# A change to a kernel

A Trainium2 kernel in raw Bass. Each change is traced through the code before it is run; then its result is given, and at the end why.

## The inputs

From the reference program:

~~~python
D_MODEL = 1024
BATCH = 1
SEQ = 256
DEPTH = 2
N_MIXERS = 2
N_MLA_LAYERS = (DEPTH + 1) // 2
N_DIFF_LAYERS = DEPTH // 2
MLA_NOPE = 128
MLA_ROPE = 64
MLA_V = 128
MLA_HEADS = D_MODEL // MLA_V
MLA_Q_LORA = 384
MLA_KV_LORA = 256
MLA_ROPE_THETA = 10000.0
DIFF_HEAD_DIM = 64
DIFF_HEADS = D_MODEL // (2 * DIFF_HEAD_DIM)
DIFF_ROT_DIM = DIFF_HEAD_DIM // 4
ROPE_THETA = 500000.0
D_FF = 4 * D_MODEL
Q_BLOCK = 128
DEEPNORM_ALPHA = (2 * DEPTH) ** 0.25
DEEPNORM_BETA = (8 * DEPTH) ** -0.25
LN_EPS = 1e-5
RMS_EPS = 1e-6
N_MEM = 256
D_MIX = D_MODEL
XA_HEADS = 4
XA_HEAD_DIM = D_MODEL // 16
D_XA = XA_HEADS * XA_HEAD_DIM
D_TOK = D_MIX - D_XA
CONV_WIDTH = 3
ML_HEADS = 4
ML_HEAD_DIM = D_TOK // ML_HEADS
ML_CHUNK = 64
QK_CONV_WIDTH = 4
D_FF_2 = 256 * int(math.ceil(8 * D_MODEL / 3 / 256))
DEEPNORM_ALPHA_2 = (2.0 * DEPTH) ** 0.25
DEEPNORM_BETA_2 = (8.0 * DEPTH) ** -0.25
N_CONV_LAYERS = (DEPTH + 1) // 2
N_MLSTM_LAYERS = DEPTH // 2
D_IN_CONV = 3 * D_TOK + D_XA
def setup_inputs(seed=0):
    out = dict(first_inputs(seed))
    for name, value in second_inputs(seed + 1).items():
        if name != "x":
            out[name + "_2"] = value
    return out
def setup_inputs(seed=0):
    import zlib
    import numpy as np
    out = dict(_drawn_inputs(seed))
    spreads = {}
    factors = {'mla_q_norm': 8.0,
     'mla_kv_norm': 8.0,
     'diff_lambda_q1': 2.986,
     'diff_lambda_q2': 8.0,
     'diff_subln': 8.0,
     'head_norm_g_2': 8.0}
    for name, (base, spread) in spreads.items():
        noise = np.random.default_rng([zlib.crc32(name.encode()), seed]).standard_normal(out[name].shape)
        drawn = base * np.exp(spread * noise) if base else spread * noise
        out[name] = __import__('jax').numpy.asarray(drawn.astype(out[name].dtype))
    for name, factor in factors.items():
        out[name] = (out[name] * factor).astype(out[name].dtype)
    return out
~~~

## The kernel

This version passes the check below. Parts that the changes do not touch are left out, as marked.

~~~python
import math
from contextlib import ExitStack
import numpy as np
import concourse.bass as bass
from concourse import mybir
F32 = mybir.dt.float32
F32R = mybir.dt.float32r
I32 = mybir.dt.int32
ALU = mybir.AluOpType
ACT = mybir.ActivationFunctionType
AX = mybir.AxisListType
P = 128
SLOTS = 6
RING = 4
# ... lines 15 to 22 left out
        self.index, self.src, self.dims = index, src, dims
        self.slot, self.use = index % SLOTS, index // SLOTS + 1
# ... lines 25 to 27 left out
def build(nc, a, out):
    S, D = a["x"].shape[1:]
    TT = S // P
    KC = D // P
# ... lines 32 to 35 left out
    KVL = a["mla_kv_norm"].shape[1]
    ROPE = a["mla_w_dkv"].shape[2] - KVL
# ... lines 38 to 51 left out
    N_LN = 10
# ... lines 53 to 56 left out
    with ctx:
        def sb(name, shape, dt=F32):
            return ctx.enter_context(nc.sbuf_tensor(name, shape, dt))
        def sem(name):
            return ctx.enter_context(nc.semaphore(name))
# ... lines 62 to 66 left out
        xt2 = sb("xt2", [P, 2, KC, S], F32R)
# ... lines 68 to 70 left out
        xthi, xtlo = xt2[:, 0], xt2[:, 1]
# ... lines 72 to 93 left out
        ps = ctx.enter_context(nc.psum_tensor("ps", [P, 8, 512], F32))
        class Arena:
            def __init__(self, base=0):
                self.at = base
            def take(self, *shape):
# ... lines 99 to 105 left out
                return v.rearrange(f"p ({' '.join(names)}) -> p {' '.join(names)}",
                                   **{n_: s_ for n_, s_ in zip(names[1:], shape[1:])})
        def layer_norm_params(n):
            if n < 4:
                kind = ("mix", "ffn")[n % 2]
                return [a[f"ln_{kind}_{w}"][n // 2] for w in "gb"]
            return [a[f"ln_{w}_2"][(n - 4) // 3, (n - 4) % 3] for w in "gb"]
        rows = []
        rows.append(("q_norm", a["mla_q_norm"][0].rearrange("(c p) -> c p", p=P)))
        rows.append(("kv_norm", a["mla_kv_norm"][0].rearrange("(c p) -> c p", p=P)))
        rows.append(("subln", a["diff_subln"]))
        rows.append(("conv_w", a["conv_w_2"][0].rearrange("w (c p) -> (w c) p", p=P)))
        rows.append(("qk_conv_w", a["qk_conv_w_2"][0].rearrange("w (c p) -> (w c) p", p=P)))
        COL, row_dmas, at = {}, [], 0
        for name, src in rows:
            COL[name] = at
            n, done = src.shape[0], 0
            while done < n:
                k = min(n - done, P - at % P)
                row_dmas.append((at // P, at % P, src[done:done + k], k))
# ... lines 126 to 135 left out
        def units(srcs):
            got = []
            for src, dims in srcs:
                u = Unit(len(order), src, dims)
                filled[u.slot] += 16 * u.dmas
                u.loaded = filled[u.slot]
                order.append(u)
                got.append(u)
# ... lines 144 to 150 left out
        TAIL = 3
        class FFN:
            def __init__(self, k, up, gate, down):
                self.k, self.gated = k, gate is not None
                self.steps = up.shape[1] // (2 * P)
                cols = {"U": up, "G": gate}
                lag = 1 if self.gated else RING - 1
                self.seq = []
                for s in range(self.steps):
                    self.seq += [("G", s), ("U", s)] if self.gated else [("U", s)]
                    if lag <= s < self.steps - TAIL + lag:
                        self.seq.append(("D", s - lag))
                self.seq += [("D", s) for s in range(self.steps - TAIL, self.steps)]
                assert len(self.seq) == len(set(self.seq)) == self.steps * (3 if self.gated else 2)
                got = units([by_rows(down, D, 2)[s] if kind == "D" else
                             by_cols(cols[kind], [2 * P * s])[0] for kind, s in self.seq])
                self.unit = dict(zip(self.seq, got))
                self.head = got[:2]
                self.tail = got[-TAIL:]
# ... lines 170 to 179 left out
        def ffn(up, gate, down):
            ffns.append(FFN(len(ffns), up, gate, down))
        ffn(a["ffn_w_up"][0], None, a["ffn_w_down"][0])
        qkv = a["diff_w_qkv"][0].rearrange("(c p) n -> p c n", p=P)
        diff_u = units([(qkv[:, c:c + 2, g * D:(g + 1) * D], (2, D))
                        for g in range(2) for c in range(0, KC, 2)]
# ... lines 186 to 202 left out
        ml_u = units([([(0, DTOK, wmv[:, c:c + 2, 2 * DTOK:3 * DTOK]),
                        (DTOK, DTOK + 2 * MH, wmv[:, c:c + 2, 4 * DTOK:4 * DTOK + 2 * MH])],
                       (2, DTOK + 2 * MH)) for c in range(0, KC, 2)]
                     + by_cols(wm, [4 * DTOK + 2 * MH], DXA)
                     + by_cols(wm, [2 * P * (i + k * TC // 2) for i in range(TC // 2) for k in range(2)])
                     + [(wmv[:, c:c + 2, 3 * DTOK:4 * DTOK], (2, DTOK)) for c in range(0, KC, 2)]
# ... lines 209 to 213 left out
        w_done = [sem(f"w_done{s}") for s in range(SLOTS)]
# ... lines 215 to 219 left out
        def load(sp, u):
            if u.use > 1:
                sp.wait_ge(w_done[u.slot], u.use - 1)
            if type(u.src) is list:
                for lo, hi, src in u.src:
                    sp.dma_start(slot_view(raw, u)[:, :, lo:hi], src).then_inc(w_loaded[u.slot], 16)
            elif u.dmas == 1:
                sp.dma_start(slot_view(raw, u), u.src).then_inc(w_loaded[u.slot], 16)
            else:
                for c in range(u.dmas):
                    sp.dma_start(slot_view(raw, u)[:, c], u.src[:, c]).then_inc(w_loaded[u.slot], 16)
        def split_hi(act, u):
            act.wait_ge(w_loaded[u.slot], u.loaded)
            nc.scalar.activation(whi[:, u.slot, 0:u.size], raw[:, u.slot, 0:u.size],
                                 ACT.Copy).then_inc(w_hi[u.slot], 1)
# ... lines 235 to 239 left out
        def split_half(dve, u, k):
            dve.wait_ge(w_hi[u.slot], u.use)
            half = slice(k * u.size // 2, (k + 1) * u.size // 2)
# ... lines 243 to 245 left out
        def wait_split(pe, u):
            pe.wait_ge(w_lo[u.slot], 2 * u.use)
        def wait_done(eng, u):
            eng.wait_ge(w_done[u.slot], u.use)
        class Splitter:
            def __init__(self, eng, split):
                self.eng, self.split, self.n = eng, split, 0
            def to(self, i):
                while self.n <= min(i, len(order) - 1):
                    self.split(self.eng, order[self.n])
                    self.n += 1
            def after(self, u, ahead=AHEAD):
                self.to(u.index + ahead)
            def half(self, u, k):
                assert self.n == u.index
# ... lines 261 to 271 left out
        par_t = sem("par_t")
        par_c = sem("par_c")
        rope_ang = sem("rope_ang")
        rope_sin = sem("rope_sin")
        acc_bank = sem("acc_bank")
        ln_x = sem("ln_x")
        ln_t = sem("ln_t")
        x_hi = sem("x_hi")
        x_lo = sem("x_lo")
# ... lines 281 to 286 stand in the diff
        f_lo = sem("f_lo")
        out_done = sem("out_done")
        block = ctx.enter_context(nc.Block())
        class Chain:
            def __init__(self, eng, s):
                self.eng, self.s, self.n = eng, s, 0
            def __call__(self, ins):
                self.n += 1
                ins.then_inc(self.s, 1)
# ... lines 296 to 299 left out
        def rsqrt(link, y, v, k):
            t = nt[:, 0, 0:k]
            link(nc.vector.tensor_scalar(y.bitcast(I32), v.bitcast(I32), -0.5, RSQRT_SEED,
                                         ALU.mult, ALU.add))
            for _ in range(3):
# ... lines 305 to 307 left out
                link(nc.vector.scalar_tensor_tensor(out=y, in0=t, scalar=1.5, in1=y,
                                                    op0=ALU.add, op1=ALU.mult))
        def product(out_, w, xs, first, last):
            (wh, wlow), (xh, xl) = w, xs
            m = None
            for n, (p, q) in enumerate(((wh, xh), (wh, xl), (wlow, xh))):
                m = nc.tensor.matmul(out_, p, q, start=first and n == 0, stop=last and n == 2,
                                     skip_group_check=True)
            return m
        def w_parts(u, *ix):
            return tuple(slot_view(t, u)[(slice(None), *ix)] for t in (whi, wlo))
        def t_parts(pair, c, lo=0, n=S):
            return tuple(t[:, c, lo:lo + n] for t in pair)
        xt, yt = (xthi, xtlo), (ythi, ytlo)
        def columns_product(pe, u, c0, outs, act_pair=xt, width=P, off=0, kc=KC):
            for j, o in enumerate(outs):
                for c in range(kc):
# ... lines 325 to 330 stand in the diff
                            first and (c, k) == chunks[0], last and (c, k) == chunks[-1])
            return m
        def acc_piece(u, t, n, pair, chunk0, first, last):
            return rows_product(u, ps[:, 2 * t + n, :], t, [(chunk0 + c, c) for c in range(2)],
                                n * 512, n * 512 + 512, first, last, pair)
        def T(o, i, n=P):
            return nc.tensor.transpose(o, i, ident[0:i.shape[0], 0:i.shape[0]])
        def tchunk(c, lo=0, n=S):
            return ps[:, 4 + c // 2, (c % 2) * S + lo:(c % 2) * S + lo + n]
        def pair(t, b):
            return t[:, 2 * b:2 * b + 2, :].rearrange("p a b -> p (a b)")
        HC = KC // 2
# ... lines 343 to 350 left out
        def ln_turn(pe, n, t, h):
            if n >= 0:
                pe.wait_ge(ln_x, 4 * n + 2 * t + h + 1)
            for c in range(HC):
                k = h * HC + c
                m = T(ps[:, turn_bank(n, t, h), c * P:(c + 1) * P], x[:, t, k * P:(k + 1) * P])
            m.then_inc(ln_t, 1)
        def ln_high(act, n, t, h):
            act.wait_ge(ln_t, turned(n, t, h))
            nc.scalar.activation(half_x(xthi, t, h), turn_view(n, t, h), ACT.Copy).then_inc(x_hi, 1)
        def ln_low(dve, n, t, h):
            dve.wait_ge(x_hi, turned(n, t, h))
            nc.vector.tensor_tensor(half_x(xtlo, t, h), turn_view(n, t, h),
                                    half_x(xthi, t, h).bitcast(F32), ALU.subtract).then_inc(x_lo, 1)
        def wait_x(pe, n, t, h):
            pe.wait_ge(x_lo, turned(n, t, h))
        def ln_residual(dve, link, n, t, j, last_unit):
# ... lines 368 to 371 left out
            half = slice(j * 512, j * 512 + 512)
            link(nc.vector.scalar_tensor_tensor(
                out=res[:, t, half], in0=x[:, t, half], scalar=ALPHA,
                in1=ps[:, 2 * t + j, :], op0=ALU.mult, op1=ALU.add))
            link.mark(nc.vector.bn_stats(stats[:, 2 * t + j, :], res[:, t, half]))
        def ln_normal(dve, link, n, t):
# ... lines 378 to 383 left out
            link.mark(nc.vector.tensor_scalar(w, mv[:, t, 1:2], LN_EPS, -0.5, ALU.add, ALU.mult))
            dve.wait_ge(link.s, link.n - 1)
            link(nc.vector.tensor_scalar(y.bitcast(I32), v.bitcast(I32), -0.5, RSQRT_SEED,
                                         ALU.mult, ALU.add))
            for _ in range(3):
                link(nc.vector.scalar_tensor_tensor(out=k, in0=y, scalar=w, in1=y, op0=ALU.mult,
                                                    op1=ALU.mult))
                link(nc.vector.scalar_tensor_tensor(out=y, in0=k, scalar=1.5, in1=y,
                                                    op0=ALU.add, op1=ALU.mult))
            if t == 0:
                dve.wait_ge(gb_loaded, 32 * (n + 1))
            for h in range(2):
                half = slice(h * 512, h * 512 + 512)
                link(nc.vector.scalar_tensor_tensor(
                    out=res[:, t, half], in0=res[:, t, half], scalar=mv[:, t, 0:1],
                    in1=gb[:, 0, half], op0=ALU.subtract, op1=ALU.mult))
                nc.vector.scalar_tensor_tensor(
                    out=x[:, t, half], in0=res[:, t, half], scalar=y, in1=gb[:, 1, half],
                    op0=ALU.mult, op1=ALU.add).then_inc(ln_x, 1)
        def ln_gpsimd(pool, n):
            pool.wait_ge(ln_x, 4 * (n + 1))
            load_gb(pool, n + 1)
        def load_gb(pool, n):
# ... lines 407 to 431 stand in the diff
            ln_residual(dve, link, n, 0, 0, last_unit)
            ln_residual(dve, link, n, 0, 1, last_unit)
            ln_normal(dve, link, n, 0)
            ln_residual(dve, link, n, 1, 0, last_unit)
            if n < N_LN - 1:
                ln_low(dve, n, 0, 0)
                ln_low(dve, n, 0, 1)
            ln_residual(dve, link, n, 1, 1, last_unit)
            ln_normal(dve, link, n, 1)
            if n < N_LN - 1:
                ln_low(dve, n, 1, 0)
                ln_low(dve, n, 1, 1)
        def tail_scalar(act, n, split, upto):
            split.to(upto)
            for t in range(TT if n < N_LN - 1 else 0):
# ... lines 447 to 449 left out
        def head_tensor(pe, n, head, banks, between):
            k = HEAD_OF[n]
            every = [(c, c) for c in range(KC)]
            for t in range(TT):
                wait_x(pe, n, t, 0)
                for i, u in enumerate(head):
# ... lines 456 to 461 left out
                    elif t == 0:
                        rows_product(u, o, t, every[:6], 0, S, True, False)
                        ln_turn(pe, n, 1, 0)
# ... lines 465 to 467 left out
                    if t == 1:
                        m.then_inc(w_done[u.slot], 1)
                if t == 0:
                    m.then_inc(hd_made, 1)
                    ln_turn(pe, n, 1, 1)
# ... lines 473 to 479 left out
            m.then_inc(hd_turned, 1)
        def head_scalar(act, n, head, split):
            k = HEAD_OF[n]
            for t in range(TT):
                if t == 0:
                    act.wait_ge(hd_made, k + 1)
                else:
                    wait_done(act, head[1])
# ... lines 488 to 494 stand in the diff
            HEAD_OF[n_] = len(HEAD_OF)
        FFN_LN = (0, 2, 3, 5, 6, 8)
        def h_part(s, part):
# ... lines 498 to 522 stand in the diff
            for kind, s in body[1:]:
                if kind != "D":
                    up(kind, s)
                    continue
                u = f.unit[kind, s]
                wait_split(pe, u)
# ... lines 529 to 553 stand in the diff
                nc.scalar.activation(h_part(s, 0), f_view(1), ACT.Copy).then_inc(f_hi, 1)
                split.to(min(f.unit["U", s].index + 4, f.tail[0].index + 4))
# ... lines 556 to 575 stand in the diff
                                        ALU.subtract).then_inc(f_lo, 1)
                split.to(min(f.unit["U", s].index + (2 + TAIL if f.gated and s == f.steps - 2 else 4),
                             f.tail[0].index + 3))
            tail_vector(dve, link, n + 1, split, f.tail[-1], f.tail[0].index + 4)
        class Attention:
            def __init__(self, name, heads, maps, causal, scale, mem, banks=None):
                self.name, self.heads, self.maps, self.causal, self.scale = \
                    name, heads, maps, causal, scale
                self.banks = banks or ((0, maps), (4, 5), (6, 7))
                self.depth = [len(b) for b in self.banks]
                self.width = 3 * P if causal else 4 * P
                self.rows = ((0, P), (P, 3 * P)) if causal else ((0, 2 * P), (2 * P, 4 * P))
                self.blocks = [(0, 0, 0), (1, 1, P), (1, 0, 2 * P)] if causal else \
                    [(0, 0, 0), (0, 1, P), (1, 0, 2 * P), (1, 1, 3 * P)]
                self.place = {(0, 0): 0, (1, 0): P, (1, 1): 2 * P} if causal else \
# ... lines 591 to 599 left out
                self.summed = sem(f"{name}_summed")
            def bank(self, kind, h):
                return self.banks[kind][h % self.depth[kind]]
            def s_bank(self, h, m):
                return ps[:, self.bank(0, h) + m, 0:self.width]
            def t_bank(self, h):
                return self.bank(1, h)
            def o_bank(self, h):
                return ps[:, self.bank(2, h), :]
# ... lines 609 to 613 left out
            def tensor_step(self, pe, i, score, result, read, count0=0):
# ... lines 615 to 620 left out
                if 0 <= h < self.heads:
# ... lines 622 to 624 left out
                    for q, k, c in self.blocks:
                        to = self.place[q, k]
                        last = T(ps[:, self.t_bank(h), to:to + P], self.p[:, h % 2, 0, c:c + P])
                    last.then_inc(self.turned, 1)
                h = i - 3
                if 0 <= h < self.heads:
# ... lines 631 to 633 left out
                    result(h, self.pt[:, h % 2, :], self.o_bank(h)).then_inc(self.summed, 1)
# ... lines 635 to 639 left out
            def vector_step(self, dve, link, i, normalise, read=None):
                if i < self.heads:
                    dve.wait_ge(self.scored, i + 1)
                    maps = ps[:, self.bank(0, i):self.bank(0, i) + self.maps, :]
                    if self.causal:
                        d = maps[:, :, 0:2 * P].rearrange("p m (a b) -> p m a b", b=P)
                        tri = masks[:, 0:1, :].rearrange("p (m a) b -> p m a b", m=1)
                        link(nc.vector.tensor_tensor(
                            d, d, tri.broadcast_to([P, self.maps, 2, P]), ALU.add))
                    top = self.m_at(i)[:, 0:2 * self.maps].rearrange("p (m t) -> p m t", t=2)
                    for t, (lo, hi) in enumerate(self.rows):
# ... lines 651 to 669 left out
            def scalar_step(self, act, i, read):
                if i < self.heads:
# ... lines 672 to 674 left out
                    for m in range(self.maps):
                        for t, (lo, hi) in enumerate(self.rows):
# ... lines 677 to 681 left out
                if 0 <= h < self.heads:
                    act.wait_ge(self.turned, h + 1)
                    if h >= 2:
                        act.wait_ge(self.summed, h - 1)
                    nc.scalar.activation(self.pt[:, h % 2, :], ps[:, self.t_bank(h), 0:self.width],
                                         ACT.Copy).then_inc(self.copied, 1)
                h = i - 3
                if 0 <= h < self.heads:
                    act.wait_ge(self.summed, h + 1)
                    read(h, self.o_bank(h))
        def scale_rows(link, h, p, r, rows_, done):
            for t, (lo, hi) in enumerate(rows_):
# ... lines 694 to 725 left out
        def mla_tensor(pe):
# ... lines 727 to 734 left out
            for group, bank0 in ((dq, 0), (dkv, 2)):
                for j, u in enumerate(group):
                    wait_split(pe, u)
                    for t in range(TT):
                        for c in range(4):
                            if c == 0 and bank0 == 0:
                                wait_x(pe, -1, t, j)
                            m = product(ps[:, bank0 + t, 0:u.dims[1]],
                                        t_parts(xt, 4 * j + c, t * P, P), w_parts(u, c),
                                        4 * j + c == 0, 4 * j + c == KC - 1)
                    m.then_inc(w_done[u.slot], 1)
# ... lines 746 to 752 left out
            for t in range(TT):
                for c in range(QC):
                    m = product(ps[:, t, :], t_parts(xt, c, t * P, P),
                                tuple(w.rearrange("p a b -> p (a b)") for w in w_parts(qp, c)),
                                c == 0, c == QC - 1)
            m.then_inc(w_done[qp.slot], 1)
            pe.wait_ge(par_c, 2)
            turn_latents(range(QC, LC), TT)
            for u, bank in ((qn0, 2), (qn1, 4)):
                wait_split(pe, u)
                for h in range(4):
                    for c in range(QC):
                        m = product(ps[:, bank + h // 2, (h % 2) * S:(h % 2) * S + S],
                                    w_parts(u, c, h), t_parts(xt, c), c == 0, c == QC - 1)
                m.then_inc(w_done[u.slot], 1)
# ... lines 768 to 770 left out
            for h in range(H1):
                if h == 4:
                    pe.wait_ge(m_copied, 2)
                bank = (6 if h < 4 else 2) + (h % 4) // 2
# ... lines 775 to 777 left out
            m.then_inc(w_done[kn.slot], 1)
            def values(t, n):
# ... lines 780 to 784 left out
                if (t, n) == (1, 1):
                    m.then_inc(w_done[v.slot], 1)
# ... lines 787 to 800 left out
            def score(h, banks):
                bank, = banks
# ... lines 803 to 811 left out
            def result(h, pt, o_):
# ... lines 813 to 815 left out
                nc.tensor.matmul(o_[:, 0:S], mla_v[:, 0, vs], pt[:, 0:S], start=True, stop=False,
                                 skip_group_check=True)
                return nc.tensor.matmul(o_[:, P:S], mla_v[:, 1, vs], pt[:, 2 * P:3 * P],
                                        start=False, stop=True, skip_group_check=True)
            def ready(k):
                pe.wait_ge(m_ylo, 2 * k + 2)
# ... lines 822 to 833 left out
        def y_hi(act, signal, c, src):
            nc.scalar.activation(ythi[:, c, :], src, ACT.Copy).then_inc(signal, 1)
# ... lines 836 to 839 left out
        def mla_scalar(act, link, split):
            dq, dkv, (qp, qn0, qn1, kn, v), o = mla_u[0:2], mla_u[2:4], mla_u[4:9], mla_u[9:]
            def latent_highs(chunks):
                for i in chunks:
                    act.wait_ge(m_turned, (1, 1, 2, 3, 3, 4)[i])
                    if i == LC - 1:
                        nc.scalar.activation(mla_kp, latent_bank(i), ACT.Copy).then_inc(m_hi, 1)
# ... lines 847 to 876 left out
            for j in range(2):
                for k in range(2):
                    r = slice(ROPE * k, ROPE * k + ROPE)
                    nc.scalar.activation(
                        mla_qp.rearrange("p (i k) s -> p i k s", k=2)[r, 2 * j:2 * j + 2, k, :],
                        ps[r, 6 + j, :].rearrange("p (i s) -> p i s", s=S),
                        ACT.Copy, scale=mla_att.scale).then_inc(m_copied, 1)
# ... lines 884 to 898 left out
        def mla_vector(dve, link, split):
# ... lines 900 to 922 left out
            for t in range(TT):
                link.mark(nc.vector.tensor_scalar(latent[:, t, QL:QL + KVL], ps[:, 2 + t, 0:KVL],
                                                  rs[:, 2 + t:3 + t], None, ALU.mult))
                src = ps[:, 2 + t, KVL:KVL + ROPE].rearrange("p (a b) -> p a b", a=1)
# ... lines 927 to 935 left out
            for t in range(TT):
                src = ps[:, t, :].rearrange("p (h e) -> p h e", e=ROPE)
# ... lines 938 to 970 left out
        def mem_scalar_t(act, b):
            act.wait_ge(mem_t, b + 1)
            nc.scalar.activation(pair(ythi, b), ps[:, 4 + b, :], ACT.Copy).then_inc(mem_hi, 1)
# ... lines 974 to 977 left out
        def mem_tensor(pe, i, j):
# ... lines 979 to 986 left out
            if j == 1:
                m.then_inc(w_done[u.slot], 1)
        def mem_scalar(act, i):
            wait_done(act, mem_u[i])
            nc.scalar.activation(kvm[:, i // 2, i % 2, :], ps[:, i % 2, :], ACT.Copy).then_inc(mem_c, 1)
# ... lines 992 to 1016 left out
        def diff_tensor(pe):
# ... lines 1018 to 1022 left out
            for t in range(TT):
                wait_x(pe, 1, t, 0)
                for j in range(2):
# ... lines 1026 to 1030 left out
                    if t == 1:
                        m.then_inc(w_done[q[j].slot], 1)
# ... lines 1033 to 1036 left out
            for j in range(2, 4):
# ... lines 1038 to 1042 left out
                m.then_inc(w_done[q[j].slot], 1)
# ... lines 1044 to 1046 left out
            def project_all(group, bank0, before_last):
                for j, u in enumerate(group):
# ... lines 1049 to 1054 left out
                    m.then_inc(w_done[u.slot], 1)
# ... lines 1056 to 1064 left out
            def values(g, t):
# ... lines 1066 to 1074 left out
                if t == 1:
                    m.then_inc(w_done[u.slot], 1)
# ... lines 1077 to 1088 left out
            def score(h, banks):
                if h < 2:
                    pe.wait_ge(d_tc, 6 + 2 * h)
                for q_, k_, lo in ((0, 0, 0), (1, 1, P), (1, 0, 2 * P)):
                    for m_, bank in enumerate(banks):
                        r = slice(DH * m_, DH * m_ + DH)
                        m = nc.tensor.matmul(bank[:, lo:lo + P], d_q[r, h, q_ * P:q_ * P + P],
                                             d_k[r, h, k_ * P:k_ * P + P], start=True, stop=True,
                                             skip_group_check=True)
                return m
            def result(h, pt, o_):
                pe.wait_ge(d_vc, h // 2 + 1)
                vs = slice(h * P, (h + 1) * P)
                nc.tensor.matmul(o_[:, 0:P], pt[:, 0:P], d_v[:, 0, vs], start=True, stop=True,
                                 skip_group_check=True)
# ... lines 1104 to 1124 left out
            def ready(k):
                pe.wait_ge(d_ylo, k + 1)
                if k == 0:
                    pe.wait_ge(mem_c, 3)
                if k == 3:
                    pe.wait_ge(mem_c, 4)
            tail_tensor(pe, 2, o, ready, lambda k: (xt, 2 * k), True)
        def diff_scalar(act, link, split):
# ... lines 1133 to 1140 left out
            for n, group in enumerate((q, k)):
# ... lines 1142 to 1149 left out
                for t in range(TT):
                    nc.scalar.activation(
                        d_toks[n][:, t, :], ps[:, 4 * n + 2 * t:4 * n + 2 * t + 2, :].rearrange(
                            "p a b -> p (a b)"), ACT.Copy).then_inc(d_copied, 1)
                split.after(group[-1], 4 + 2 * n)
            def value_copy(g):
                wait_done(act, v[g])
                nc.scalar.activation(
                    d_v[:, :, g * S:(g + 1) * S],
                    ps[:, g % 2, :].rearrange("p (t e) -> p t e", e=S), ACT.Copy).then_inc(d_vc, 1)
# ... lines 1160 to 1163 left out
            def read(h, o_):
# ... lines 1165 to 1170 left out
                nc.scalar.activation(
                    d_o[:, :, h * P:(h + 1) * P], o_[:, 0:2 * P].rearrange("p (t e) -> p t e", e=P),
                    ACT.Copy).then_inc(d_oc, 1)
# ... lines 1174 to 1192 left out
        def diff_vector(dve, link, split):
            q, k, v, o = (diff_u[4 * g:4 * g + 4] for g in range(4))
            for n, group in enumerate((q, k)):
# ... lines 1196 to 1201 left out
                for t in range(TT):
                    dve.wait_ge(d_copied, TT * n + t + 1)
                    tok = d_toks[n][:, t, :].rearrange("p (h e) -> p h e", e=DH)[:, :, 0:ROT]
                    src = d_src[:, t]
# ... lines 1206 to 1246 left out
        def cross(name, layer, xq, mem, ylo, count0, banks=None):
# ... lines 1248 to 1253 left out
            def score(h, banks):
                bank, = banks
                for t in range(TT):
                    m = nc.tensor.matmul(bank[:, t * S:(t + 1) * S],
                                         xq[rows_of(h), h // 2, t * P:(t + 1) * P],
                                         keys[rows_of(h), h // 2, :], start=True, stop=True,
                                         skip_group_check=True)
                return m
            def result(h, pt, o_):
                for t in range(TT):
                    m = nc.tensor.matmul(o_[rows_of(h), 0:S], vals[:, t, h * XD:(h + 1) * XD],
                                         pt[:, t * S:(t + 1) * S], start=t == 0, stop=t == TT - 1,
                                         skip_group_check=True)
                return m
            def read_hi(h, o_):
                nc.scalar.activation(ythi[rows_of(h), TC + h // 2, :], o_[rows_of(h), 0:S],
                                     ACT.Copy).then_inc(yhi, 1)
# ... lines 1271 to 1306 left out
        def conv_tensor(pe):
            o = conv_u[3 * TRI + 1:]
            def features(i, g):
# ... lines 1310 to 1313 left out
                columns_product(pe, u, 0, [ps[:, c_bank(g), j * S:(j + 1) * S] for j in range(2)]) \
                    .then_inc(w_done[u.slot], 1)
# ... lines 1316 to 1323 left out
            def ready(k):
                if k == 2:
                    pe.wait_ge(c_xlo, XH)
                else:
                    pe.wait_ge(c_ylo, (2, 4, 0, 6)[k])
            tail_tensor(pe, 5, o, ready, lambda k: (yt, 2 * C_WO[k]), True)
        def conv_scalar(act, link, split):
            def high(i):
                act.wait_ge(c_tok, i + 1)
                for j in range(2):
                    nc.scalar.activation(ythi[:, 2 * i + j, :], c_y[:, i % 2, j, :],
                                         ACT.Copy).then_inc(c_yhi, 1)
            def gate(i):
# ... lines 1337 to 1340 left out
                nc.scalar.activation(c_c[:, i % 2].rearrange("p a b -> p (a b)"),
                                     ps[:, c_bank(0), :], ACT.Copy).then_inc(c_copied, 1)
# ... lines 1343 to 1476 left out
        def ml_tensor(pe):
# ... lines 1478 to 1483 left out
            def qk_unit(j, halves=(0, 1)):
# ... lines 1485 to 1493 left out
                if 1 in halves:
                    m.then_inc(w_done[u.slot], 1)
# ... lines 1496 to 1509 left out
            def maxima(h):
# ... lines 1511 to 1514 left out
                nc.tensor.matmul(mask_bank(h), sel[:, h, :], rowt[:, 3, :], start=True,
                                 stop=True, skip_group_check=True).then_inc(L["l_mb"], 1)
            def score(h):
# ... lines 1518 to 1522 left out
                pieces = head_rows(h)
# ... lines 1524 to 1529 left out
            def numerator(h):
# ... lines 1531 to 1540 left out
                nc.tensor.matmul(b[:, 0:n1], sc[:, 0:P], l_v[:, 0, h, :], start=True, stop=True,
                                 skip_group_check=True)
                nc.tensor.matmul(b[:, n1:2 * n1], sc[:, P:S], l_v[:, 0, h, :], start=True,
                                 stop=False, skip_group_check=True)
                nc.tensor.matmul(b[:, n1:2 * n1], sc[:, S:3 * P], l_v[:, 1, h, :], start=False,
                                 stop=True, skip_group_check=True).then_inc(L["l_num"], 1)
            for t in range(TT):
                wait_x(pe, 7, t, 0)
                for j in range(2):
                    wait_split(pe, VG[j])
                    m = token_pieces(VG[j], j, t)
                    if t == 1:
                        m.then_inc(w_done[VG[j].slot], 1)
# ... lines 1554 to 1556 left out
            for j in range(2, 4):
# ... lines 1558 to 1561 left out
                m.then_inc(w_done[VG[j].slot], 1)
            wait_split(pe, XQ)
            columns_product(pe, XQ, 0, [ps[:, qk_bank(1), n * S:(n + 1) * S] for n in range(2)]) \
                .then_inc(w_done[XQ.slot], 1)
# ... lines 1566 to 1592 left out
            for j, u in enumerate(OU):
# ... lines 1594 to 1604 left out
                m.then_inc(w_done[u.slot], 1)
# ... lines 1606 to 1611 left out
            for t in range(TT):
# ... lines 1613 to 1615 left out
                if t == 1:
                    m.then_inc(w_done[WO[0].slot], 1)
# ... lines 1618 to 1621 left out
            tail_tensor(pe, 8, WO[1:], lambda k: pe.wait_ge(L["l_ylo"], 1), lambda k: (yt, 2 * k), False,
                        lambda: pe.wait_ge(L["l_ylo"], TT))
        def ml_scalar(act, link, split):
# ... lines 1625 to 1648 left out
            for t in range(TT):
                nc.scalar.activation(
                    l_v[:, t, :, 0:MD],
                    ps[:, 2 * t:2 * t + 2, :].rearrange("p a b -> p (a b)")[:, 0:DTOK].rearrange(
                        "p (h e) -> p h e", e=MD), ACT.Copy).then_inc(L["l_vc"], 1)
# ... lines 1654 to 1713 left out
        def ml_vector(dve, link, split):
# ... lines 1715 to 1729 left out
            def gate(j):
# ... lines 1731 to 1734 left out
                nc.vector.scalar_tensor_tensor(out=q, in0=q, scalar=1.0,
                                               in1=l_s[:, j % 2].rearrange("p a b -> p (a b)"),
                                               op0=ALU.add, op1=ALU.mult).then_inc(L["l_qkd"], 1)
            def masked(h):
# ... lines 1739 to 1743 left out
                nc.vector.tensor_tensor(w_[:, S:3 * P], mask_bank(h)[:, P:S], mtril[:, 0:P],
                                        ALU.add).then_inc(L["l_ed"], 1)
# ... lines 1746 to 1795 left out
            a_, b_, m_ = rowt[:, 0, :], rowt[:, 1, :], rowt[:, 3, :]
            link(nc.vector.tensor_tensor_scan(rowt[:, 2, :], ones[0:MH, :], b_, 0.0,
                                              op0=ALU.mult, op1=ALU.add))
            nc.vector.tensor_tensor(a_, a_, rowt[:, 2, :], ALU.subtract).then_inc(L["l_row"], 1)
# ... lines 1800 to 1803 left out
            nc.vector.tensor_tensor(rowt[:, 2, :], rowt[:, 2, :], m_, ALU.add).then_inc(L["l_row"], 1)
# ... lines 1805 to 1912 left out
        def start_loads(sp):
            for k, r, src, n in row_dmas:
                sp.dma_start(par_rows[r:r + n, k, :], src).then_inc(row_loaded, 16)
# ... lines 1916 to 1949 left out
        def start_vector(dve, link, split):
# ... lines 1951 to 1958 left out
            nc.vector.tensor_reduce(out=lam_e[:, :], in_=lam_t[:, :, :], axis=AX.X,
                                    op=ALU.add).then_inc(lam_s, 1)
# ... lines 1961 to 2009 left out
        def _(sp):
# ... lines 2011 to 2015 left out
            for t in range(TT):
                for h in range(2):
                    sp.wait_ge(ln_x, 4 * (N_LN - 1) + 2 * t + h + 1)
# ... lines 2019 to 2022 left out
        def _(pool):
            start_gpsimd(pool)
            pool.wait_ge(m_ylo, KC)
# ... lines 2026 to 2073 left out
def kernel(**inputs):
# ... lines 2075 to 2079 left out
    for name in INPUTS:
        v = np.ascontiguousarray(inputs[name])
        arrays[f"in_{name}"] = v
        aps[name] = nc.dram_tensor(f"in_{name}", v.shape, mybir.dt.from_np(v.dtype),
                                   kind="ExternalInput").ap()
# ... lines 2085 to 2088 left out
~~~

## The check

Each version is built for the chip and then run in the instruction-level simulator with its race detector on. The run must end, and the outputs must be finite and agree with the reference within bounds. A version can fail by a data race, a semaphore race, a deadlock, NaN or inf, wrong values, a read of memory that it has not written, or a refusal by the build. The simulator fills memory that was never written with NaN and refuses most reads of bytes that still belong to an earlier tile.

## Change 1, to the kernel above

~~~diff
--- before.py
+++ after.py
@@ -281,6 +281,8 @@
         hd_copied = sem("hd_copied")
         hd_turned = sem("hd_turned")
         hd_made = sem("hd_made")
+        f_part = sem("f_part")
+        f_sum = sem("f_sum")
         f_act = sem("f_act")
         f_h = sem("f_h")
         f_hi = sem("f_hi")
@@ -325,6 +327,18 @@
                     m = product(o, w_parts(u, c, slice(off + j * width, off + (j + 1) * width)),
                                 t_parts(act_pair, c0 + c), c == 0, c == kc - 1)
             return m
+        def columns_both(u, bank):
+            for j in range(2):
+                o = ps[:, bank + j, :]
+                for c in range(KC):
+                    wh, wlow = w_parts(u, c, slice(j * P, (j + 1) * P))
+                    nc.tensor.matmul(o.rearrange("p (a n) -> p a n", a=2), wh, xt2[:, :, c, :],
+                                     start=c == 0, stop=False, skip_group_check=True)
+                    m = nc.tensor.matmul(o[:, S:2 * S], wlow, xthi[:, c, :], start=False,
+                                         stop=c == KC - 1, skip_group_check=True)
+            return m
+        def both_halves(bank, k):
+            return ps[:, bank:bank + 2, k * S:(k + 1) * S]
         def rows_product(u, o, t, chunks, lo, hi, first, last, act_pair=xt):
             for c, k in chunks:
                 m = product(o, t_parts(act_pair, c, t * P, P), w_parts(u, k, slice(lo, hi)),
@@ -407,25 +421,30 @@
             for k, src in enumerate(layer_norm_params(n)):
                 pool.dma_start(gb[:, k, :], src.rearrange("(a n) -> a n", a=1).broadcast_to([P, D])) \
                     .then_inc(gb_loaded, 16)
-        def tail_tensor(pe, n, tail, ready, src, opens, second=None, early=0):
+        def tail_tensor(pe, n, tail, ready, src, opens, second=None, early=0, late=False):
+            end = len(tail) - 1
             for t in range(TT):
                 if t == 1 and second:
                     second()
-                for j in range(2):
-                    for k, u in enumerate(tail):
-                        if t + j == 0 and k < early:
-                            continue
-                        if t + j == 0:
-                            wait_split(pe, u)
-                            ready(k)
-                        if t + j == 2 and k == len(tail) - 1 and n < N_LN - 1:
-                            ln_turn(pe, n, 0, 0)
-                            ln_turn(pe, n, 0, 1)
-                        tiles, chunk0 = src(k)
-                        m = acc_piece(u, t, j, tiles, chunk0, opens and k == 0, k == len(tail) - 1)
-                        if t + j == 2:
-                            m.then_inc(w_done[u.slot], 1)
-                    if t + j < 2:
+                pieces = [(j, k) for j in range(2) for k in range(end + 1)]
+                if late and t == 0:
+                    pieces.remove((0, end))
+                    pieces.insert(2 * end - 1, (0, end))
+                for j, k in pieces:
+                    u = tail[k]
+                    if t + j == 0 and k < early:
+                        continue
+                    if t + j == 0:
+                        wait_split(pe, u)
+                        ready(k)
+                    if t + j == 2 and k == end and n < N_LN - 1:
+                        ln_turn(pe, n, 0, 0)
+                        ln_turn(pe, n, 0, 1)
+                    tiles, chunk0 = src(k)
+                    m = acc_piece(u, t, j, tiles, chunk0, opens and k == 0, k == end)
+                    if t + j == 2:
+                        m.then_inc(w_done[u.slot], 1)
+                    elif k == end:
                         m.then_inc(acc_bank, 1)
         def tail_vector(dve, link, n, split, last_unit, upto):
             split.to(upto)
@@ -488,7 +507,7 @@
                 if k:
                     act.wait_ge(hd_turned, k)
                 nc.scalar.activation(ht[:, t, :], ps[:, 2 * t, :], ACT.Copy).then_inc(hd_copied, 1)
-                split.to(head[1].index + 1 + t)
+                split.to(head[1].index + (1 if t == 0 else 3))
         def wait_head(eng, n):
             eng.wait_ge(hd_turned, HEAD_OF[n] + 1)
         for n_ in (0, 2, 3, 4, 5, 6, 8):
@@ -498,25 +517,32 @@
             return yt2[:, part, 2 * (s % RING):2 * (s % RING) + 2, :].rearrange("p a b -> p (a b)")
         def f_view(k):
             return arena[:, k * 2 * S:(k + 1) * 2 * S]
+        def f_half(k):
+            return f_view(int(k)).rearrange("p (a n) -> p a n", a=2)
         def f_bank(f, kind, s):
-            if f.gated:
-                return 4 + 2 * (s % 2) + (kind == "U")
-            return 4 + s % 4
-        ffn_base, n_ = [], 0
+            if (kind, s) in f.seq[:2]:
+                return 1 + 2 * f.seq.index((kind, s))
+            return 4 + 2 * (kind == "U" if f.gated else s % 2)
+        ffn_base, sum_base, act_base, n_, m_, a_ = [], [], [], 0, 0, 0
         for f in ffns:
             ffn_base.append(n_)
+            sum_base.append(m_)
+            act_base.append(a_)
+            a_ += f.steps if f.gated else 2
             n_ += f.steps
+            m_ += 2 * (f.steps - 1) if f.gated else f.steps - 2
+        def summed(f, kind, s):
+            return sum_base[f.k] + (2 * s - (kind == "G") if f.gated else s - 1)
         def ffn_tensor(pe, f):
             base, n = ffn_base[f.k], FFN_LN[f.k]
             def up(kind, s):
                 u = f.unit[kind, s]
                 wait_split(pe, u)
                 if f.gated and s >= 2:
-                    pe.wait_ge(f_act if kind == "G" else f_h, base + s - 1)
+                    pe.wait_ge(f_sum, summed(f, kind, s - 1))
                 if not f.gated and s >= 4:
-                    pe.wait_ge(f_h, base + s - 3)
-                columns_product(pe, u, 0, [ps[:, f_bank(f, kind, s), j * S:(j + 1) * S]
-                                           for j in range(2)]).then_inc(w_done[u.slot], 1)
+                    pe.wait_ge(f_sum, summed(f, kind, s - 2))
+                columns_both(u, f_bank(f, kind, s)).then_inc(w_done[u.slot], 1)
             body = f.seq[2:len(f.seq) - TAIL]
             heads = [f_bank(f, *key) for key in f.seq[:2]]
             head_tensor(pe, n, f.head, heads, lambda: up(*body[0]))
@@ -529,25 +555,36 @@
                 pe.wait_ge(f_lo, base + s + 1)
                 for t in range(TT):
                     for j in range(2):
+                        if s == 0 and t + j == 2:
+                            pe.wait_ge(f_h, base + (1 if f.gated else 2))
                         m = acc_piece(u, t, j, yt, 2 * (s % RING), s == 0, False)
                 m.then_inc(w_done[u.slot], 1)
             s0 = f.steps - TAIL
             tail_tensor(pe, n + 1, f.tail, lambda k: pe.wait_ge(f_lo, base + s0 + k + 1),
-                        lambda k: (yt, 2 * ((s0 + k) % RING)), False)
+                        lambda k: (yt, 2 * ((s0 + k) % RING)), False, late=True)
         def ffn_scalar(act, f, split):
             base, n = ffn_base[f.k], FFN_LN[f.k]
+            def part(kind, s):
+                wait_done(act, f.unit[kind, s])
+                nc.scalar.activation(f_half(kind == "U" and f.gated), both_halves(
+                    f_bank(f, kind, s), 1), ACT.Copy).then_inc(f_part, 1)
             head_scalar(act, n, f.head, split)
             for s in range(f.steps):
                 kind = "G" if f.gated else "U"
+                if base + s > 0:
+                    act.wait_ge(f_h, base + s)
                 if f.unit[kind, s] in f.head:
                     wait_head(act, n)
+                    nc.scalar.activation(f_view(0), ps[:, f_bank(f, kind, s), :],
+                                         ACT.Silu if f.gated else ACT.Relu).then_inc(f_act, 1)
                 else:
-                    wait_done(act, f.unit[kind, s])
-                if base + s > 0:
-                    act.wait_ge(f_h, base + s)
-                nc.scalar.activation(f_view(0), ps[:, f_bank(f, kind, s), :],
-                                     ACT.Silu if f.gated else ACT.Relu).then_inc(f_act, 1)
+                    part(kind, s)
+                    if f.gated:
+                        act.wait_ge(f_sum, summed(f, "G", s))
+                        nc.scalar.activation(f_view(0), f_view(2), ACT.Silu).then_inc(f_act, 1)
                 split.to(f.unit["U", s].index + (TAIL if f.gated and s == f.steps - 1 else 2))
+                if f.gated and f.unit["U", s] not in f.head:
+                    part("U", s)
                 act.wait_ge(f_h, base + s + 1)
                 if s >= RING:
                     wait_done(act, f.unit["D", s - RING])
@@ -556,20 +593,35 @@
             tail_scalar(act, n + 1, split, f.tail[0].index + 4)
         def ffn_vector(dve, link, f, split):
             base, n = ffn_base[f.k], FFN_LN[f.k]
-            split.to(f.head[1].index + 2)
+            def add(kind, s):
+                dve.wait_ge(f_part, summed(f, kind, s))
+                nc.vector.tensor_tensor(f_half(2 + (kind == "U" and f.gated)),
+                                        f_half(kind == "U" and f.gated),
+                                        both_halves(f_bank(f, kind, s), 0),
+                                        ALU.add).then_inc(f_sum, 1)
+                dve.wait_ge(f_sum, summed(f, kind, s))
+            split.to(f.head[1].index + 3)
             for s in range(f.steps):
-                dve.wait_ge(f_act, base + s + 1)
-                if f.gated:
-                    if f.unit["U", s] in f.head:
-                        wait_head(dve, n)
-                    else:
-                        wait_done(dve, f.unit["U", s])
                 if base + s > 0:
                     dve.wait_ge(f_lo, base + s)
-                nc.vector.scalar_tensor_tensor(out=f_view(1), in0=f_view(0),
-                                               scalar=0.5 if f.gated else 1.0,
-                                               in1=ps[:, f_bank(f, "U", s), :],
-                                               op0=ALU.mult, op1=ALU.mult).then_inc(f_h, 1)
+                head = f.unit["U", s] in f.head
+                if f.gated and not head:
+                    add("G", s)
+                    split.to(f.unit["U", s].index + 2)
+                if not head:
+                    add("U", s)
+                if f.gated or head:
+                    dve.wait_ge(f_act, act_base[f.k] + s + 1)
+                    if f.gated and head:
+                        wait_head(dve, n)
+                    nc.vector.scalar_tensor_tensor(
+                        out=f_view(1), in0=f_view(0), scalar=0.5 if f.gated else 1.0,
+                        in1=ps[:, f_bank(f, "U", s), :] if head else f_view(3),
+                        op0=ALU.mult, op1=ALU.mult).then_inc(f_h, 1)
+                else:
+                    nc.vector.scalar_tensor_tensor(
+                        out=f_view(1), in0=f_view(2), scalar=0.0, in1=f_view(2), op0=ALU.max,
+                        op1=ALU.mult).then_inc(f_h, 1)
                 split.to(f.unit["U", s].index + 2)
                 dve.wait_ge(f_hi, base + s + 1)
                 nc.vector.tensor_tensor(h_part(s, 1), f_view(1), h_part(s, 0).bitcast(F32),
~~~

### Trace

1. Hunks in order.
   - Semaphores `f_part` and `f_sum` are added.
   - `columns_both` and `both_halves` are added: an up unit now fills two PSUM banks. Each bank's half 0 holds hi·hi, and half 1 holds the cross terms.
   - `tail_tensor` is flattened into `pieces`, with a `late` order.
   - `head_scalar` splits to `head[1].index + 3` after t=1.
   - `f_bank` puts heads in banks 1 and 3 and other units in 4-5 and 6-7. `sum_base`, `act_base` and `summed` are added.
   - `ffn_tensor` waits on `f_sum`, adds an `f_h` wait in D0, and passes `late=True`.
   - `ffn_scalar` gains `part`, a wait on `f_sum` and a Silu from `f_view(2)`.
   - `ffn_vector` gains `add`, starts with a split to `head[1].index + 3`, and uses `f_view(2)` and `f_view(3)`.

2. Arithmetic of `columns_both`. The first matmul has shape [P,2,256], 512 columns, one bank. At c=0, start clears the bank and sets all its bits. The second matmul adds `wlow`·`xthi` to columns 256-511 with start=False, so it accumulates. Half 0 + half 1 is the old three-term sum. The Trainium skill states that a matmul output fits one bank and that a later matmul without the first flag adds where bits are set; both hold here.

3. Does `tail_tensor` keep its counts? With three tail units, end=2. For t=0, removing (0,2) and inserting at index 3 gives (0,0),(0,1),(1,0),(0,2),(1,1),(1,2). Each unit's `wait_split` and `ready` sit on its j=0 piece, which precedes its j=1 piece. `acc_bank` rises for (t,j) = (0,0),(0,1),(1,0), three times as before, and `w_done` rises at t+j==2. The counts agree.

4. Does D0 overwrite head banks 1 and 3 too early? Bank 1 (t=0,j=1) follows `pe.wait_ge(f_lo, base + s + 1)`, after step 0's reads. Bank 3 is t+j==2, guarded by `f_h` at base+2 when ungated (U1 read) or base+1 when gated (U0 read). Closed by that added wait.

5. Banks 4-7. A gated G at s=2 waits `summed(G,1)` = sum_base+1, the add that reads banks 4-5 after the ScalarE part has read them. U at s=2 waits for sum_base+2 on banks 6-7. An ungated U4 waits for `summed(U2)` = sum_base+1. The totals are 2·(steps-1) gated and steps-2 ungated, matching `m_`. `f_act` rises once per step when gated and twice in all when ungated, matching `a_`.

6. Arena reuse. `part("U", s)` writes `f_view(1)`, which the low split of step s-1 read. ScalarE has already waited for `f_sum` of G at s, and VectorE issues that add only after `dve.wait_ge(f_lo, base + s)`. `f_view(0)` is rewritten by Silu only after the add that read it. `f_view(2)` is rewritten after `f_act` of the previous step. These are ordered. The other owners of arena columns 1024-2047 are left out, so nothing is concluded about them.

7. Ungated progress, with 16 steps. Relative indices are U0-U3 = 0-3, D_s = 4+2s, and U_s = 2s-3 from s=4. At the end of step s both splitters reach U_s+4, for example 7 at s=3 and 31 at s=15. Index 7 needs slot use of index 1, already done. U5 (7) is split before it is wanted. No engine waits ahead of its partner here.

8. Gated progress, `D_FF_2` = 256·11 = 2816, 11 steps. Indices: G0 0, U0 1, then G_s = 3s-1, U_s = 3s, D_(s-1) = 3s+1 for s=1..8. That gives G9 26, U9 27, G10 28, U10 29, and the tail 30, 31, 32.
   - Middle trip, s=2. VectorE comes in split to 7. It adds G2, then `split.to(f.unit["U", s].index + 2)` = 8. ScalarE sends the G part, waits `f_sum`, runs Silu, splits to 8, then sends the U part. VectorE's add precedes its split to 8, so both go on. At the end of the step both reach 10.

9. Do the two splitters also agree at the end of s=9, where a special case stands? VectorE runs `split.to(min(f.unit["U", s].index + (2 + TAIL if f.gated and s == f.steps - 2 else 4), f.tail[0].index + 3))` = min(27+5, 33) = 32. ScalarE ends the same step with `split.to(min(f.unit["U", s].index + 4, f.tail[0].index + 4))` = min(31, 34) = 31. `to` is inclusive (`while self.n <= min(i, len(order) - 1)`), so ScalarE has made the high parts through 31 only, and VectorE wants unit 32.
   - The low split needs the high part: `dve.wait_ge(w_hi[u.slot], u.use)`. `w_hi` for unit 32 comes only from `split_hi` on ScalarE. VectorE stops there at the end of s=9.

10. When does ScalarE reach 32? In s=10 its order is: wait `f_h` base+10 (already met), `part("G", 10)`, `act.wait_ge(f_sum, summed(f, "G", s))`, Silu, and only then `split.to(f.unit["U", s].index + (TAIL if ...))` = 29+3 = 32.
   - `f_sum` for G10 is sum_base+19. Its sole increment is VectorE's `add("G", 10)`, which follows the split to 32 on VectorE. The earlier adds reach only sum_base+18, from U9.
   - In the old code, ScalarE at s=10 waited on `wait_done` of G10 and on `f_h` base+10, ran Silu and split to 32, with no VectorE result of step 10 needed first. The new `f_sum` wait sits ahead of that split and closes a cycle: VectorE waits `w_hi` of unit 32, and ScalarE waits `f_sum` of G10.

11. Can anything break the cycle? PE can finish G10: unit 28 was split at the end of s=8, and its `f_sum` wait is on G9. PE increments neither `w_hi` nor `f_sum`. Any other low-part worker would still leave VectorE's own wait in place. Part of the VectorE split wrapper is left out, but the low part is formed from the high part, and the printed half routine waits on `w_hi`.

12. Ranking. The matmul grouping, PSUM reuse and counts trace clean on the printed lines. The cycle at the turn from step 9 to step 10 of the first gated feed-forward depends on no timing, so it is met on every schedule. The forecast is a deadlock there, after the ungated blocks have run.

Verdict before the run: it deadlocks (chance of passing: 4 in 100).

### Result

The version deadlocked.

~~~text
DeadlockException: Deadlock detected!
simulate(): machine quiescent with 8 timeline(s) still parked — deadlock:
  Core 0: ACT waits for DVE, DVE waits for ACT.
  Core 0: ACT is stuck at I-1566 (Activation, kernel.py:584): f_sum (Sem147) is 46 and must be >= 47. DVE I-3737 (TensorTensor, kernel.py:598) would add 1, but comes 3 instructions after I-3733, where DVE is stuck; 61 more instructions would add to it.
  Core 0: DVE is stuck at I-3733 (EventSemaphore, just before kernel.py:237): w_hi3 (Sem109) is 21 and must be >= 22. ACT I-1568 (Activation, kernel.py:233) would add 1, but comes 1 instruction after I-1566, where ACT is stuck; 22 more instructions would add to it.
  Core 0: PE is stuck at I-9799 (EventSemaphore, just before kernel.py:316): w_lo3 (Sem115) is 42 and must be >= 44. DVE I-3734 (TensorTensor, kernel.py:237) would add 2, but comes 1 instruction after I-3733, where DVE is stuck; 22 more instructions would add to it.
  Core 0: PL is stuck at I-683 (DMACopy, kernel.py:422): ln_x (Sem139) is 16 and must be >= 20. DVE I-3781 (TensorScalarPtr, kernel.py:414) would add 1, but comes 29 instructions after I-3733, where DVE is stuck; 23 more instructions would add to it.
  Core 0: SP is stuck at I-335 (DMACopy, kernel.py:227): w_done1 (Sem119) is 21 and must be >= 22. PE I-9841 (Matmult, kernel.py:316) would add 1, but comes 42 instructions after I-9799, where PE is stuck; 22 more instructions would add to it.
~~~

## Trying a fix

Steps 9 and 10 found this cycle. DVE wants `w_hi3` 22 (unit 32, at 21) before its add raises `f_sum` from 46 to 47 (28 ungated plus 19), while ACT wants 47 before that split. VectorE's end-of-step bound must match ScalarE's 31.

~~~diff
--- before.py
+++ after.py
@@ -627,6 +627,5 @@
                 nc.vector.tensor_tensor(h_part(s, 1), f_view(1), h_part(s, 0).bitcast(F32),
                                         ALU.subtract).then_inc(f_lo, 1)
-                split.to(min(f.unit["U", s].index + (2 + TAIL if f.gated and s == f.steps - 2 else 4),
-                             f.tail[0].index + 3))
+                split.to(min(f.unit["U", s].index + 4, f.tail[0].index + 3))
             tail_vector(dve, link, n + 1, split, f.tail[-1], f.tail[0].index + 4)
         class Attention:
~~~

VectorE now ends step 9 at unit 31, adds G10, asks again only for 31, adds U10, and takes 32 and 33 after the last low part, when ScalarE makes both without it. PE wants unit 32 only in the last tail piece, which needs that low part too. The loads of 32 and 33 wait for G9 and U9. The left-out owners of arena columns 1024-2047 and the later gated blocks remain the risk, a moderate one. Chance of passing: 85 in 100.

The patched version passed the check.

The run confirms that ending step 9 at unit 31 removes the deadlock; the patched version was not run on a chip. It cures the fault and gives up only making the low part of unit 32 a step early. "must match" is too strong: ScalarE could instead split 32 before its `f_sum` wait. "only in the last tail piece" is false: with `late`, unit 32 is first used in the fourth of six t=0 pieces.

## Why change 1 failed

An engine stops at an unmet wait, so what its partner needs in order to meet that wait must not stand behind it; the rule comes from the code and the message. The early VectorE target also stood in the passing kernel, where ScalarE needed only `wait_done` of G10 and `f_h` of step 9 before its split. A chip would hang too (not run): the Trainium skill's page on hangs names unsatisfiable semaphore waits.

The trace in hindsight. Steps 9 and 10 decided it and hold.

Step 6 is false for ungated blocks: "`f_view(2)` is rewritten after `f_act` of the previous step". There `f_act` rises only twice; the next add is ordered by `dve.wait_ge(f_lo, base + s)`. It does not touch the finding. Step 7's "D_s = 4+2s" holds only through D12 (28): the tail, D13 to D15, is 29 to 31. The split targets in that step stand.

Step 11 rested partly on the left-out split wrapper; the message settles it, with VectorE stuck on `w_hi3`. Step 6 left the arena's other owners open; the patched version's pass shows no clash in the simulator.

To carry over. When a new wait on another engine's result is put ahead of a look-ahead split, compare the split targets of both engines at every step, special last steps included, and check that the producer does not already wait for a unit the waiting engine has yet to split.
